# A change to a kernel

A Trainium2 kernel in Tile for eight cores. Each change is traced through the code before it is run; then its result is given, and at the end why.

## The inputs

From the reference program:

~~~python
D_MODEL = 1024
BATCH = 1
SEQ = 1024
DEPTH = 1
D_MIX = D_MODEL
GDN_HEADS = 4
GDN_HEAD_DIM = 128
GDN_WIDTH = GDN_HEADS * GDN_HEAD_DIM
POOL_WINDOWS = (2, 4, 8, 16)
POOL_GROUPS = len(POOL_WINDOWS)
POOL_WIDTH = D_MIX - GDN_WIDTH
POOL_GROUP_DIM = POOL_WIDTH // POOL_GROUPS
CONV_K = 4
CHUNK = 64
D_FF = ((8 * D_MODEL // 3 + 255) // 256) * 256
D_IN = 4 * GDN_WIDTH + 2 * GDN_HEADS + POOL_WIDTH
N_MOD = 9
EPS = 1e-6
kernel_name = "hybrid_gdn_pool_macaron_adaln"
_drawn_inputs = setup_float32
def setup_float32(seed: int = 0) -> dict:
    key = jax.random.key(0)
    ks = jax.random.split(key, 24)
    f32 = jnp.float32
    L, D = DEPTH, D_MODEL
    def nrm(k, shape, scale):
        return jax.random.normal(k, shape, f32) * scale
    def gain(k, shape):
        return 1.0 + 0.02 * jax.random.normal(k, shape, f32)
    dt = jnp.exp(jax.random.uniform(ks[11], (L, GDN_HEADS), f32, np.log(1e-3), np.log(1e-1)))
    return {
        "x": nrm(ks[0], (BATCH, SEQ, D), 1.0),
        "c": nrm(ks[1], (BATCH, D), 1.0),
        "w_ada": nrm(ks[2], (L, D, N_MOD * D), 0.5 * D ** -0.5),
        "b_ada": nrm(ks[3], (L, N_MOD * D), 0.01),
        "norm_ffn1": gain(ks[4], (L, D)),
        "ffn1_gate": nrm(ks[5], (L, D, D_FF), D ** -0.5),
        "ffn1_up": nrm(ks[6], (L, D, D_FF), D ** -0.5),
        "ffn1_down": nrm(ks[7], (L, D_FF, D), D_FF ** -0.5),
        "norm_mix": gain(ks[8], (L, D)),
        "w_in": nrm(ks[9], (L, D, D_IN), D ** -0.5),
        "conv_w": nrm(ks[10], (L, CONV_K, 3 * GDN_WIDTH), CONV_K ** -0.5),
        "a_log": jnp.log(jax.random.uniform(ks[12], (L, GDN_HEADS), f32, 1.0, 16.0)),
        "dt_bias": dt + jnp.log(-jnp.expm1(-dt)),
        "gdn_norm": gain(ks[13], (L, GDN_HEAD_DIM)),
        "pool_w": nrm(ks[14], (L, POOL_GROUPS, POOL_GROUP_DIM, POOL_GROUP_DIM), POOL_GROUP_DIM ** -0.5),
        "pool_scale": gain(ks[15], (L, POOL_WIDTH)),
        "w_out": nrm(ks[16], (L, D_MIX, D), D_MIX ** -0.5),
        "norm_ffn2": gain(ks[17], (L, D)),
        "ffn2_gate": nrm(ks[18], (L, D, D_FF), D ** -0.5),
        "ffn2_up": nrm(ks[19], (L, D, D_FF), D ** -0.5),
        "ffn2_down": nrm(ks[20], (L, D_FF, D), D_FF ** -0.5),
        "final_norm": gain(ks[21], (D,)),
    }
def setup_float32(seed=0):
    import zlib
    import numpy as np
    out = dict(_drawn_inputs(seed))
    spreads = {}
    factors = {'b_ada': 5.518,
     'norm_ffn1': 8.0,
     'norm_mix': 8.0,
     'a_log': 2.745,
     'gdn_norm': 38.744,
     'pool_scale': 28.714,
     'norm_ffn2': 40.699,
     'final_norm': 7.84}
    for name, (base, spread) in spreads.items():
        noise = np.random.default_rng([zlib.crc32(name.encode()), seed]).standard_normal(out[name].shape)
        drawn = base * np.exp(spread * noise) if base else spread * noise
        out[name] = __import__('jax').numpy.asarray(drawn.astype(out[name].dtype))
    for name, factor in factors.items():
        out[name] = (out[name] * factor).astype(out[name].dtype)
    return out
def setup_inputs():
    return {k: jnp.asarray(v).astype(jnp.bfloat16) for k, v in setup_float32(0).items()}
~~~

## The kernel

This version passes the check below. Parts that the changes do not touch are left out, as marked.

~~~python
import math
import concourse.bass as bass
from concourse import mybir
from concourse.libnrt import PhysicalAddress, get_dma_mask_from_physical, logical_to_physical_core_id
BF = mybir.dt.bfloat16
F32 = mybir.dt.float32
I32 = mybir.dt.int32
AF = mybir.ActivationFunctionType
ALU = mybir.AluOpType
AX = mybir.AxisListType
GROUPS = [list(range(8))]
ALL = ("core_a", "core_b", "hbm")
EPS = 1e-6
HL = 16
TE = 128 + HL
OW = 1026
# ... lines 17 to 19 left out
PRE = 132
# ... lines 21 to 37 left out
def _body(tc, nc, pid, ins, outs, cp, bp, aw, ap, wp, op, pp, pq):
    def bank(name, dtype=F32):
        return pp.tile([128, 512 if dtype == F32 else 1024], dtype, tag="bank", name=name)
    def bank2(name, dtype=F32):
        return pq.tile([128, 512 if dtype == F32 else 1024], dtype, tag="bank2", name=name)
    def H(t, h):
        return t[:, h * 128:(h + 1) * 128]
    def pv(t, n):
        return t.rearrange("p (h t) -> p h t", h=n)
    def W(name, shape, dtype, offset):
        return aw.tile(shape, dtype, name=name, offset=offset)
    def P(name, shape, dtype, offset):
        return ap.tile(shape, dtype, name=name, offset=offset)
    def exchange(out, in_, **kw):
        with tc.collective(replica_groups=GROUPS, shared_outs=[out], sems=1) as cc:
            (recv,) = cc.sems
            inc = cc.remote_dma_broadcast_einops(out, in_, remote_sem=recv, **kw)
            cc.wait_inc(recv, inc, acquire=[out])
    def dep(later, earlier, sync=True):
        tc.add_manual_dep(later.ins, earlier.ins.name, mybir.DependencyInfo(
            mybir.DependencyClass.Sync if sync else mybir.DependencyClass.NoSync, mybir.DependencyReason.DATA), reason="order")
# ... lines 59 to 64 left out
    def act_t(*a, **kw):
        ins_ = nc.scalar.activation(*a, **kw)
        dep(ins_, tab["load"], False)
        tab["users"].append(ins_)
        return ins_
# ... lines 70 to 132 left out
    ident = cp.tile([128, 128], BF, name="ident")
# ... lines 134 to 149 left out
    cs = cp.tile([128, 1], BF, name="cs")
# ... lines 151 to 155 left out
        ps = bank("ps_mod" + nm)
# ... lines 157 to 164 left out
    def modsum(lo, hi, every):
        i1 = nc.vector.tensor_reduce(modc[:, lo:hi], every[:].rearrange("p r f -> p f r"), axis=AX.X, op=ALU.add)
        nc.vector.tensor_tensor(modc[:, lo:hi], modc[:, lo:hi], vec[:, lo:hi], op=ALU.add)
        return i1
    sc = cp.tile([128, 3, 8], F32, name="sc")
    def scales(i, m, v):
        nc.vector.tensor_scalar(sc[:, i], modc[:, m * 8:m * 8 + 8], 1.0, None, op0=ALU.add)
        return nc.vector.tensor_tensor(sc[:, i], sc[:, i], vec[:, v:v + 8], op=ALU.mult)
    def warm(n, after=None, bk=None):
        ps = (bk or bank)("warm")
        mm = after
        for _ in range(n):
            m1 = nc.tensor.matmul(ps[:, 0:256], lhsT=ones[:], rhs=wsrc[:], start=True, stop=True)
            if mm is not None:
                dep(m1, mm, False)
            mm = m1
        return mm
# ... lines 182 to 193 left out
    def norm_half(hf):
        for i in range(hf * 4, hf * 4 + 4):
# ... lines 196 to 201 left out
            elif i % 2 == 0:
                i1 = nc.scalar.activation(junk[:], xt[:, i], AF.Square, accum_out=ss[:, i:i + 1])
                if hf == 1:
                    dep(i1, last["a"], False)
            else:
                i1 = nc.vector.scalar_tensor_tensor(junk[:], xt[:, i], 1.0, xt[:, i], op0=ALU.mult, op1=ALU.mult,
# ... lines 208 to 233 left out
    for _ in norm_half(0):
        pass
    lastv = last["v"]
    def gate_up(gt, ut, rhs, width, nm, place, recvs):
# ... lines 238 to 269 left out
        with tc.collective(replica_groups=GROUPS, shared_outs=[r_[:] for r_ in recvs], sems=3) as cc:
            sems = cc.sems
            incs = []
            for c in range(3):
                gate(c, 1)
                up(c, 1)
                incs.append(cc.remote_dma_broadcast_einops(recvs[c][:], acts[c][:], remote_sem=sems[c],
# ... lines 277 to 290 left out
    for _ in range(2):
# ... lines 292 to 306 left out
    tri = cp.tile([128, 128], BF, name="tri")
# ... lines 308 to 314 left out
    maskt = cp.tile([128, 128], F32, name="maskt")
# ... lines 316 to 327 left out
    lmask = cp.tile([128, 7, 128], BF, name="lmask")
# ... lines 329 to 334 left out
    flag = cp.tile([128, 1], F32, name="flag")
# ... lines 336 to 338 left out
    invc = cp.tile([128, 4, 128], F32, name="invc")
# ... lines 340 to 356 left out
    xoT = op.tile([128, 8, TE], BF, name="xoT")
    hm = cp.tile([128, 2, 8], F32, name="hm")
    everyb, _ = modpart(16, 40, "b", wadaA, 0)
# ... lines 360 to 362 left out
    dw = bp.tile([128, 8 * OW], BF, name="dw", tag="xt")
# ... lines 364 to 367 left out
        ps = bank2("ps_xo", BF)
# ... lines 369 to 371 left out
    ps = bank2("ps_xh", BF)
# ... lines 373 to 396 left out
    def norm_T(xT, w, si, shift, out, nm):
        ps = bank("ps_n" + nm)
        for j0, j1 in (JB if nm == "2" else [(0, 4), (4, 6), (6, 8)]):
            sq = wp.tile([128, 512], BF, name="sqn")
# ... lines 401 to 431 left out
    wadaB1 = dw[:, 6144:8192]
    wadaB2 = P("wadaB2", [128, 2048], BF, 41472)
# ... lines 434 to 455 left out
    ps = bank2("ps_ba")
# ... lines 457 to 463 left out
    act_t(ya[:], ya[:], AF.Exp, scale=-1.0)
    act_t(ya[:], ya[:], AF.Ln, bias=onec[:])
    sp = cp.tile([128, 8], F32, name="sp")
    nc.vector.scalar_tensor_tensor(sp[:], y[:], 0.0, ya[:], op0=ALU.max, op1=ALU.add)
    gg = cp.tile([128, 4], F32, name="gg")
    nc.vector.tensor_tensor(gg[:], sp[:, 4:8], nega[:], op=ALU.mult)
    gh = cp.tile([128, 2, 4], BF, name="gh")
    nc.vector.tensor_copy(gh[:, 0], gg[:])
    nc.vector.tensor_tensor(gh[:, 1], gg[:], gh[:, 0], op=ALU.subtract)
    ghn = cp.tile([128, 2, 4], BF, name="ghn")
    nc.vector.tensor_scalar(ghn[:], gh[:], -1.0, None, op0=ALU.mult)
    table("exp_and_others")
    beta = cp.tile([128, 4], F32, name="beta")
    act_t(beta[:], sp[:, 0:4], AF.Exp, scale=-1.0)
    pre = P("pre", [128, 12, PRE], BF, 16384)
    def run(gen):
        for _ in gen:
            pass
    def project(ch, bk, ev=None):
        ps = bk("ps_pj%d" % ch)
        for m in range(2):
            for k in range(8):
                mm = nc.tensor.matmul(ps[:, m * PRE:(m + 1) * PRE], lhsT=win[:, k, (ch + m) * 128:(ch + m + 1) * 128],
                                 rhs=h2T[:, k, TE - PRE:TE], start=(m == 0 and k == 0), stop=(m == 1 and k == 7))
                if m * k < 7:
                    yield mm
        src = ps[:, 0:2 * PRE].rearrange("p (m t) -> p m t", t=PRE)
        nc.vector.tensor_scalar(pre[:, ch:ch + 2, 0:4], src[:, :, 0:4], flag[:], None, op0=ALU.mult)
        (ev or nc.scalar.copy)(pre[:, ch:ch + 2, 4:PRE], src[:, :, 4:PRE])
        yield mm
    conv_last = [None]
    def conv(ch, bk, dst, n):
        ps = bk("ps_cv%d" % ch)
        for h in range(n):
            for t in range(4):
                mm = nc.tensor.matmul(H(ps, h), lhsT=diag[:, t * 12 + ch + h], rhs=pre[:, ch + h, t + 1:t + 129],
                                      start=(h == 0 and t == 0), stop=(h == n - 1 and t == 3))
                if h < n - 1 or t < 3:
                    yield mm
        th = wp.tile([128, 512], F32, name="ri")
        act_t(th[:, 0:n * 128], ps[:, 0:n * 128], AF.Tanh, scale=0.5)
        conv_last[0] = nc.vector.scalar_tensor_tensor(dst, th[:, 0:n * 128], 1.0, ps[:, 0:n * 128], op0=ALU.add, op1=ALU.mult)
        yield mm
    kS = P("kS", [128, 512], BF, 24672)
    qS = P("qS", [128, 512], BF, 25696)
    vS = P("vS", [128, 512], BF, 26720)
    for p in range(2):
# ... lines 511 to 516 stand in the diff
    for n in range(2):
        nc.tensor.matmul(ps[:, 4:8], lhsT=ones[:], rhs=gh[:, n], start=n == 0, stop=n == 1)
    tt = cp.tile([128, 12], F32, name="tt")
# ... lines 520 to 530 stand in the diff
    rk2 = cp.tile([128, 4], F32, name="rk2")
    ssk = cp.tile([128, 4], F32, name="ssk")
# ... lines 533 to 555 stand in the diff
        dep(i1, actd[p])
        nc.vector.reciprocal(rk2[:, h2], ssk[:, h2])
# ... lines 558 to 580 stand in the diff
    for p in range(2):
        run(project(8 + 2 * p, bank2))
    cdi = P("cdi", [128, 4, 128], BF, 23648)
    for h in range(4):
        nc.gpsimd.tensor_scalar(cdi[:, h], ident[:], et[:, 4 + h:5 + h], 0.0, op0=ALU.mult, op1=ALU.add)
    def g_keys():
        bg = nc.vector.scalar_tensor_tensor(bege[:], brk2[:], -1.0, et[:, 0:4], op0=ALU.mult, op1=ALU.mult)
        dep(bg, lastDT, False)
        ps = bank2("ps_kn", BF)
        for h in range(4):
            mm = nc.tensor.transpose(H(ps, h), H(kS, h), ident[:])
            if h < 3:
                yield mm
        for h in range(4):
            nc.vector.tensor_scalar(kd[:, h], H(ps, h), et[:, 8 + h:9 + h], None, op0=ALU.mult)
            nc.scalar.activation(ruw[:, h, 128:256], H(ps, h), AF.Identity, scale=bege[:, h:h + 1])
        yield mm
    rka = cp.tile([128, 4], F32, name="rka")
# ... lines 599 to 605 stand in the diff
        nc.vector.scalar_tensor_tensor(rka[:], rka[:], 0.5, beta[:], op0=ALU.mult, op1=ALU.mult)
        ps = bank2("ps_vn", BF)
        for h in range(4):
            mm = nc.tensor.transpose(H(ps, h), H(vS, h), ident[:])
# ... lines 610 to 641 stand in the diff
            for k in range(8):
                col = 2056 + (2 * q + m) * 128
                mm = nc.tensor.matmul(ps[:, m * TE:(m + 1) * TE], lhsT=win[:, k, col:col + 128],
                                      rhs=h2T[:, k, :], start=(m == 0 and k == 0), stop=(m == 1 and k == 7))
# ... lines 646 to 696 stand in the diff
    chain = [None]
    def seq(mm):
# ... lines 699 to 706 stand in the diff
    u = op.tile([128, 4, 128], BF, name="u")
    wn = op.tile([128, 4, 128], BF, name="wn")
    send1 = op.tile([128, 8, 192], BF, name="send1")
    s1v = send1[:].rearrange("p (h t) c -> p h t c", t=2)
    YG = op.tile([128, 2, 512], BF, name="YG")
    V = P("V", [128, 4, 128], BF, 33280)
    evac = (nc.scalar.copy, nc.vector.tensor_copy)
    def y_step(b):
        psy = []
# ... lines 716 to 722 stand in the diff
            Y = wp.tile([128, 256], BF, name="Y%d" % p)
# ... lines 724 to 751 stand in the diff
            seq(nc.tensor.matmul(H(ps, m), lhsT=H(L6T, 2 * p + m), rhs=H(Dn[p], m), start=m == 0, stop=False))
# ... lines 753 to 759 stand in the diff
            seq(nc.tensor.matmul(H(ps, m), lhsT=ident[:], rhs=H(YG[:, p], 2 + m), start=m == 0, stop=False))
# ... lines 761 to 768 stand in the diff
    cc = cm.__enter__()
    sem1, sem2 = cc.sems
    for p in range(2):
        h2 = slice(2 * p, 2 * p + 2)
        pa, pb = bank("ps_A"), bank("ps_B")
        for m in range(2):
            seq(nc.tensor.matmul(H(pa, m), lhsT=ident[:], rhs=cdi[:, 2 * p + m], start=m == 0, stop=False))
        for m in range(2):
            seq(nc.tensor.matmul(H(pa, m), lhsT=V[:, 2 * p + m], rhs=ruw[:, 2 * p + m, 128:256], start=False, stop=m == 1))
        for m in range(2):
            seq(nc.tensor.matmul(H(pb, m), lhsT=V[:, 2 * p + m], rhs=ruw[:, 2 * p + m, 0:128], start=m == 0, stop=m == 1))
        bv = pb[:, 0:256].rearrange("p (s v) -> p s v", v=64)
        if p == 0:
            nc.vector.tensor_copy(s1v[:, h2, 0, 0:128], pv(pa[:, 0:256], 2))
            nc.vector.tensor_copy(s1v[:, h2, 1, 0:128], s1v[:, h2, 0, 0:128])
            nc.scalar.copy(send1[:, 0:4, 128:192], bv)
        else:
            for t in range(2):
# ... lines 787 to 802 stand in the diff
        for m in range(2):
            seq(nc.tensor.matmul(H(pw2, m), lhsT=H(DT[p], m), rhs=ruw[:, 2 * p + m, 128:256], start=m == 0, stop=m == 1))
        for m in range(2):
# ... lines 806 to 814 stand in the diff
    wps = []
    WB = [(0, 4), (4, 6), (6, 8)]
    def w_part(ms, b, after=None):
        for m in ms:
            for d in range(*WB[b]):
                mm = nc.tensor.matmul(H(wps[b], d - WB[b][0]), lhsT=wo[:, m, d * 128:(d + 1) * 128], rhs=mix[:, m],
                                      start=(d == WB[b][0] and m == 4), stop=(d == WB[b][1] - 1 and m == 3))
                if after is not None:
                    dep(mm, after, False)
                    after = mm
        return mm
    zg = P("zg", [128, 512], BF, 19552)
    pz = bank2("ps_z")
    psq = bank2("ps_Q")
    qp = P("qp", [128, 512], BF, 28768)
    def z_part(m, after, k0, n=4):
        for k in range(k0, k0 + n):
            mm = nc.tensor.matmul(H(pz, m), lhsT=win[:, k, 1536 + m * 128:1536 + (m + 1) * 128],
                                  rhs=h2T[:, k, HL:TE], start=(m == 0 and k == 0), stop=(m == 3 and k == 7))
            if after is not None:
                dep(mm, after, False)
                after = mm
        if m == 3 and k0 == 4:
            th = wp.tile([128, 512], F32, name="ri")
            act_t(th[:], pz[:], AF.Tanh, scale=0.5)
            nc.vector.scalar_tensor_tensor(zg[:], th[:], 1.0, pz[:], op0=ALU.add, op1=ALU.mult)
        return after
    def q_part(after, n):
        for h in range(4):
            if n == 0:
                mm = nc.tensor.matmul(H(psq, h), lhsT=ident[:], rhs=H(qdT, h), start=h == 0, stop=False)
            else:
                mm = nc.tensor.matmul(H(psq, h), lhsT=wn[:, h], rhs=H(inT, h), start=False, stop=h == 3)
            dep(mm, after, False)
            after = mm
        if n == 1:
            nc.scalar.copy(qp[:], psq[:])
            table("natural_log_exp_and_others")
        return after
    def pool_part(after):
        ps = bank2("ps_pw")
        for g in range(4):
            mm = nc.tensor.matmul(H(ps, g), lhsT=pw[:, g], rhs=pld[:, g], start=g == 0, stop=g == 3)
            dep(mm, after, False)
            after = mm
# ... lines 860 to 885 stand in the diff
        return recv1[:, c, 128:192]
    def apply(out, lt, rhs, add, start=True, stop=True):
        seq(nc.tensor.matmul(out, lhsT=ident[:], rhs=add, start=start, stop=False))
        seq(nc.tensor.matmul(out, lhsT=lt, rhs=rhs, start=False, stop=stop))
    def zf(m, k0):
        chain[0] = z_part(m, chain[0], k0)
    pA = bank("ps_A4", BF)
    seq(nc.tensor.transpose(pA[:, 0:128], RT(4), ident[:]))
    nc.scalar.copy(A4[:], pA[:, 0:128])
# ... lines 895 to 901 stand in the diff
    ps = bank("ps_C")
    seq(nc.tensor.matmul(ps[:, 128:256], lhsT=RT(5), rhs=A4[:], start=True, stop=False))
# ... lines 904 to 910 stand in the diff
    ps = bank("ps_C")
# ... lines 912 to 931 stand in the diff
    nc.vector.memset(epsq[:], 512.0 * EPS * EPS)
    og = wp.tile([128, 512], F32, name="ri")
    for p in range(2):
        pp_ = slice(p * 256, (p + 1) * 256)
        pso = bank("ps_o")
        for m in range(2):
            dep(nc.tensor.matmul(H(pso, m), lhsT=u[:, 2 * p + m], rhs=H(inT, 2 * p + m), start=m == 0, stop=False), prev, False)
# ... lines 939 to 942 left out
        if p == 0:
            for ld in held[0:3]:
                dep(ld, mm)
        sq = wp.tile([128, 256], BF, name="sqk")
        nc.scalar.activation(sq[:], pso[:, 0:256], AF.Square)
        ps = bank("ps_on")
        nc.tensor.matmul(ps[:, 0:256], lhsT=ones[:], rhs=sqq[:, pp_], start=True, stop=False)
        laston = nc.tensor.matmul(ps[:, 0:256], lhsT=ones[:], rhs=sq[:], start=False, stop=True)
        ro = wp.tile([128, 256], F32, name="dn")
        act_t(ro[:], ps[:, 0:256], AF.Ln, scale=1.0 / 128, bias=epsq[:])
        act_t(ro[:], ro[:], AF.Exp, scale=-0.5)
        nc.vector.scalar_tensor_tensor(og[:, pp_], pso[:, 0:256], gcol[:], zg[:, pp_], op0=ALU.mult, op1=ALU.mult)
        nc.vector.tensor_tensor(mix[:, 2 * p:2 * p + 2].rearrange("p h t -> p (h t)"), og[:, pp_], ro[:], op=ALU.mult)
    oall = bp.tile([128, 8 * OW], BF, name="oall", tag="xt")[:].rearrange("p (r d) -> p r d", d=OW)
# ... lines 957 to 963 stand in the diff
    for b in (0, 2, 1):
        mm = w_part((2, 3), b, mm)
        for d in range(*WB[b]):
            po = H(wps[b], d - WB[b][0])
            if b == 2:
                t_ = P("x2s%d" % d, [128, 128], F32, 23552 + 512 * d)
                nc.scalar.activation(t_[:], po, AF.Identity, scale=modc[:, 40 + d:41 + d])
                nc.gpsimd.tensor_tensor(x2T[:, d], t_[:], x1T[:, d, HL:TE], op=ALU.add)
            else:
                nc.vector.scalar_tensor_tensor(x2T[:, d], po, modc[:, 40 + d:41 + d], x1T[:, d, HL:TE],
                                               op0=ALU.mult, op1=ALU.add)
# ... lines 975 to 977 left out
    for q in range(2):
        ps = bank("ps_x2")
        for k in range(4):
            mm = nc.tensor.transpose(H(ps, k), x2T[:, 4 * q + k], identf[:])
            dep(mm, last["nm"], False)
        dep(nc.scalar.copy(x2n[:, q * 512:(q + 1) * 512], ps[:]), last["na"], False)
    hinc = [cc.remote_dma_broadcast_einops(hall[q][:], h3[:, 4 * q:4 * q + 4].rearrange("p k t -> p (k t)"),
                                           remote_sem=cc.sems[q], repeat="R p f -> S p R f") for q in range(2)]
# ... lines 986 to 992 left out
    for nm, wt, bk in (("g", gl, bank), ("u", ul, bank2)):
# ... lines 994 to 1003 left out
    for b, n in ((0, 4), (1, 2)):
        sg = wp.tile([128, 512], BF, name="sg")
        act_t(sg[:, 0:n * 128], lps["g", b][:, 0:n * 128], AF.Silu)
# ... lines 1007 to 1010 left out
    for k in range(8):
        dep(nc.vector.tensor_scalar(m8d[:, k], ident[:], hm[:, 1, k:k + 1], None, op0=ALU.mult), last["nv"], False)
    m8b = P("m8b", [128, 1024], F32, 28672)
    for q in range(2):
        ps = bank("ps_m8")
# ... lines 1016 to 1032 left out
    for c in range(2):
# ... lines 1034 to 1042 left out
        incs.append(cc.remote_dma_broadcast_einops(rc2[c][:], act2[c][:], remote_sem=sems[c], rearrange="R p S f -> S p R f"))
# ... lines 1044 to 1050 left out
    def to_rank0(dst, src, sem):
        for arm in tc.SwitchCoreId([mybir.EngineType.Pool]):
            me = arm.logical % 8
            if me:
                to, mask = route(arm, me, 0)
                cc.remote_dma(dst(me), src, remote_sem=sem, pid=to.pnc, routing_id=to.rid, dma_engine_mask=mask)
# ... lines 1057 to 1062 left out
    prev = None
    for q, a in ((0, 0), (1, 0), (0, 1), (1, 1), (2, 0), (2, 1), (3, 0), (3, 1)):
# ... lines 1065 to 1072 left out
        prev = mm
# ... lines 1074 to 1082 left out
    act_t(rf, rf, AF.Ln, scale=1.0 / 1024, bias=epst[:])
    act_t(rf, rf, AF.Exp, scale=-0.5)
    for lo, hi in SENDS:
        to_rank0(lambda me: oall[:, me, lo:hi].bitcast(F32), x3g[:, lo:hi].bitcast(F32), sems[2])
# ... lines 1087 to 1098 left out
~~~

## The check

Each version is built for the chip and then run in the instruction-level simulator with its race detector on. The run must end, and the outputs must be finite and agree with the reference within bounds. A version can fail by a data race, a semaphore race, a deadlock, NaN or inf, wrong values, a read of memory that it has not written, or a refusal by the build. The simulator fills memory that was never written with NaN and refuses most reads of bytes that still belong to an earlier tile. Tile gives a tile its slot at its first write; tiles of one tag take their slots in the order in which the code first writes them, while other ready work may be reordered; a deadlock over slots is found when the kernel is built.

## Change 1, to the kernel above

~~~diff
--- before.py
+++ after.py
@@ -511,6 +511,19 @@
         run(project(4 + 2 * p, bank, nc.vector.tensor_copy))
     for p in range(2):
         run(conv(4 + 2 * p, bank, kS[:, p * 256:(p + 1) * 256], 2))
+    everyc = cp.tile([128, 8, 32], F32, name="everyc")
+    def g_mod():
+        n = 32
+        ps = bank2("ps_modc")
+        for j in range(n):
+            src = wadaB1[:, j * 128:(j + 1) * 128] if j < 16 else wadaB2[:, (j - 16) * 128:(j - 15) * 128]
+            mm = nc.tensor.matmul(ps[:, j:j + 1], lhsT=src, rhs=cs[:], start=True, stop=True)
+            if j < n - 1:
+                yield mm
+        partc = cp.tile([128, n], F32, name="partc")
+        nc.vector.tensor_copy(partc[:], ps[:, 0:n])
+        exchange(everyc[:], partc[:], repeat="R p f -> S p R f")
+        yield mm
     ps = bank2("ps_gc")
     for n in range(2):
         nc.tensor.matmul(ps[:, 0:4], lhsT=tri[:], rhs=gh[:, n], start=n == 0, stop=n == 1)
@@ -520,11 +533,13 @@
     nc.vector.tensor_copy(tt[:, 0:8], ps[:, 0:8])
     nc.vector.tensor_tensor(tt[:, 8:12], tt[:, 4:8], tt[:, 0:4], op=ALU.subtract)
     et = cp.tile([128, 12], F32, name="et")
-    act_t(et[:], tt[:], AF.Exp)
     bege = cp.tile([128, 4], F32, name="bege")
     decn = P("decn", [128, 512], BF, 21600)
     M = P("M", [128, 512], BF, 37376)
-    Lm = P("Lm", [128, 7, 512], BF, 30208)
+    Lm = P("Lm", [128, 6, 512], BF, 30208)
+    L6 = P("L6", [128, 512], BF, 36352)
+    def LV(b):
+        return L6 if b == 6 else Lm[:, b]
     kd = P("kd", [128, 4, 128], BF, 38400)
     ruw = P("ruw", [128, 4, 256], BF, 39424)
     brk2 = cp.tile([128, 4], F32, name="brk2")
@@ -533,23 +548,35 @@
     actd = []
     DT, Dn, psG = [None, None], [None, None], [None, None]
     idb = ident[:].unsqueeze(1).to_broadcast([128, 2, 128])
+    sqs, pdns = [], []
     for p in range(2):
+        sq = wp.tile([128, 256], BF, name="sqk")
+        sqs.append((sq, nc.scalar.activation(sq[:], kS[:, p * 256:(p + 1) * 256], AF.Square)))
         pdn = bank("ps_dn")
         for m in range(2):
             h = 2 * p + m
             for n in range(2):
                 nc.tensor.matmul(H(pdn, m), lhsT=gh[:, n, h:h + 1].to_broadcast([128, 128]), rhs=tri[:],
                                  start=m == 0 and n == 0, stop=False)
-                nc.tensor.matmul(H(pdn, m), lhsT=tri[:], rhs=ghn[:, n, h:h + 1].to_broadcast([128, 128]), start=False, stop=False)
             nc.tensor.matmul(H(pdn, m), lhsT=ident[:], rhs=masknb[:], start=False, stop=m == 1)
-        actd.append(act_t(decn[:, p * 256:(p + 1) * 256], pdn[:, 0:256], AF.Exp, scale=-1.0))
-        sq = wp.tile([128, 256], BF, name="sqk")
-        nc.scalar.activation(sq[:], kS[:, p * 256:(p + 1) * 256], AF.Square)
+        pdns.append(pdn)
         psG[p] = bank("ps_G")
         for m in range(2):
             nc.tensor.matmul(H(psG[p], m), lhsT=H(kS, 2 * p + m), rhs=H(kS, 2 * p + m), start=m == 0, stop=False)
         for m in range(2):
             nc.tensor.matmul(psG[p][:, 256 + m:257 + m], lhsT=H(sq, m), rhs=ones[:, 0:1], start=False, stop=m == 1)
+    for h in range(4):
+        ex = act_t(H(decn, h), H(pdns[h // 2], h % 2), AF.Exp, scale=-1.0, bias=tt[:, h:h + 1])
+        dep(ex, sqs[1][1], False)
+        if h % 2:
+            actd.append(ex)
+    act_t(et[:], tt[:], AF.Exp)
+    etb = cp.tile([128, 4], BF, name="etb")
+    nc.vector.tensor_copy(etb[:], et[:, 0:4])
+    def level(b, p, eng):
+        return eng.tensor_tensor(pv(LV(b)[:, p * 256:(p + 1) * 256], 2), pv(M[:, p * 256:(p + 1) * 256], 2),
+                                 lmask[:, b].unsqueeze(1).to_broadcast([128, 2, 128]), op=ALU.mult)
+    psl = [None, None]
     for p in range(2):
         h2 = slice(2 * p, 2 * p + 2)
         i1 = nc.vector.tensor_scalar(ssk[:, h2], psG[p][:, 256:258], 4.0 * EPS, None, op0=ALU.add)
@@ -558,23 +585,18 @@
         nc.vector.tensor_tensor(brk2[:, h2], rk2[:, h2], beta[:, h2], op=ALU.mult)
         for m in range(2):
             h = 2 * p + m
-            nc.vector.scalar_tensor_tensor(H(M, h), H(psG[p], m), brk2[:, h:h + 1], H(decn, h), op0=ALU.mult, op1=ALU.mult)
-    def level(b, p, eng):
-        return eng.tensor_tensor(pv(Lm[:, b, p * 256:(p + 1) * 256], 2), pv(M[:, p * 256:(p + 1) * 256], 2),
-                                 lmask[:, b].unsqueeze(1).to_broadcast([128, 2, 128]), op=ALU.mult)
-    psl = [None, None]
-    for p in range(2):
+            i2 = nc.vector.scalar_tensor_tensor(H(M, h), H(psG[p], m), brk2[:, h:h + 1], H(decn, h), op0=ALU.mult, op1=ALU.mult)
+            if p == 1 and m == 0:
+                dep(i2, dt0, False)
         level(0, p, nc.vector)
         psl[p] = bank("ps_L0", BF)
         for m in range(2):
             lastL0 = nc.tensor.transpose(H(psl[p], m), H(Lm[:, 0], 2 * p + m), ident[:])
-    for p in range(2):
         level(1, p, nc.vector)
         Dn[p] = wp.tile([128, 256], BF, name="Dn%d" % p)
         nc.vector.tensor_tensor(pv(Dn[p][:], 2), idb, pv(Lm[:, 0, p * 256:(p + 1) * 256], 2), op=ALU.subtract)
-    for p in range(2):
         DT[p] = wp.tile([128, 256], BF, name="DT%d" % p)
-        lastDT = nc.vector.tensor_tensor(pv(DT[p][:], 2), idb, pv(psl[p][:, 0:256], 2), op=ALU.subtract)
+        dt0 = lastDT = nc.vector.tensor_tensor(pv(DT[p][:], 2), idb, pv(psl[p][:, 0:256], 2), op=ALU.subtract)
     for b in range(2, 7):
         for p in range(2):
             lastl = level(b, p, nc.gpsimd)
@@ -599,7 +621,7 @@
     def g_values():
         rkb = cp.tile([128, 4], F32, name="rkb")
         nc.vector.tensor_scalar(rka[:].bitcast(I32), ssk[:].bitcast(I32), -0.5, float(0x5F3759DF), op0=ALU.mult, op1=ALU.add)
-        for _ in range(3):
+        for _ in range(2):
             nc.vector.tensor_tensor(rkb[:], rka[:], rka[:], op=ALU.mult)
             nc.vector.scalar_tensor_tensor(rkb[:], rkb[:], -0.5, ssk[:], op0=ALU.mult, op1=ALU.mult)
             nc.vector.scalar_tensor_tensor(rka[:], rkb[:], 1.5, rka[:], op0=ALU.add, op1=ALU.mult)
@@ -610,32 +632,24 @@
             if h < 3:
                 yield mm
         for h in range(4):
-            nc.scalar.activation(ruw[:, h, 0:128], H(ps, h), AF.Identity, scale=rka[:, h:h + 1])
+            nc.vector.tensor_scalar(ruw[:, h, 0:128], H(ps, h), rka[:, h:h + 1], None, op0=ALU.mult)
         yield mm
     L6T = P("L6T", [128, 512], BF, 37376)
+    nc.gpsimd.memset(L6T[:], 0.0)
     def g_last():
         ps = bank2("ps_L6", BF)
         for h in range(4):
-            mm = nc.tensor.transpose(H(ps, h), H(Lm[:, 6], h), ident[:])
+            mm = nc.tensor.transpose(H(ps, h), H(L6, h), ident[:])
             if h < 3:
                 yield mm
-        nc.scalar.activation(L6T[:], ps[:, 0:512], AF.Copy, scale=-1.0)
-        yield mm
-    everyc = cp.tile([128, 8, 32], F32, name="everyc")
-    def g_mod():
-        n = 32
-        ps = bank2("ps_modc")
-        for j in range(n):
-            src = wadaB1[:, j * 128:(j + 1) * 128] if j < 16 else wadaB2[:, (j - 16) * 128:(j - 15) * 128]
-            mm = nc.tensor.matmul(ps[:, j:j + 1], lhsT=src, rhs=cs[:], start=True, stop=True)
-            if j < n - 1:
-                yield mm
-        partc = cp.tile([128, n], F32, name="partc")
-        nc.vector.tensor_copy(partc[:], ps[:, 0:n])
-        exchange(everyc[:], partc[:], repeat="R p f -> S p R f")
+        nc.vector.tensor_scalar(L6T[0:64, :].rearrange("p (h t) -> p h t", t=128)[:, :, 64:128],
+                                ps[0:64, 0:512].rearrange("p (h t) -> p h t", t=128)[:, :, 64:128], -1.0, None, op0=ALU.mult)
         yield mm
     pT = P("pT", [128, 4, TE], F32, 27744)
     pld = dw[:, 7296:7808].rearrange("p (g t) -> p g t", t=128)
+    plv = [dw[:, 6144:7296].bitcast(F32).rearrange("p (g t) -> p g t", t=TE),
+           xoT[:].rearrange("p k t -> p (k t)").bitcast(F32).rearrange("p (g t) -> p g t", t=TE)]
+    pooled = P("pooled", [128, 4, 128], F32, 34304)
     def g_pool(q):
         ps = bank2("ps_p")
         for m in range(2):
@@ -646,51 +660,38 @@
                 if m * k < 7:
                     yield mm
         nc.scalar.copy(pT[:, 2 * q:2 * q + 2, :], ps[:, 0:2 * TE].rearrange("p (m t) -> p m t", t=TE))
-        if q == 0:
-            yield mm
-            return
-        i1 = nc.gpsimd.tensor_scalar(pT[:, :, 0:HL], pT[:, :, 0:HL], flag[:], 0.0, op0=ALU.mult, op1=ALU.add)
+        g0 = 2 * q
+        i1 = nc.gpsimd.tensor_scalar(pT[:, g0:g0 + 2, 0:HL], pT[:, g0:g0 + 2, 0:HL], flag[:], 0.0, op0=ALU.mult, op1=ALU.add)
         dep(i1, lastl, False)
         cur = pT
-        plv = [dw[:, 6144:7296].bitcast(F32).rearrange("p (g t) -> p g t", t=TE),
-               xoT[:].rearrange("p k t -> p (k t)").bitcast(F32).rearrange("p (g t) -> p g t", t=TE)]
         lo = 0
-        pooled = wp.tile([128, 512], F32, name="ri")[:].rearrange("p (g t) -> p g t", t=128)
-        for lvl in range(4):
+        for lvl in range(g0 + 2):
             sh = 1 << lvl
+            a = max(lvl, g0)
             nxt = plv[lvl % 2]
             lo += sh
-            nc.gpsimd.tensor_tensor(nxt[:, lvl:4, lo:TE], cur[:, lvl:4, lo:TE], cur[:, lvl:4, lo - sh:TE - sh], op=ALU.add)
-            nc.gpsimd.tensor_tensor(pooled[:, lvl], nxt[:, lvl, HL:TE], invc[:, lvl], op=ALU.mult)
+            nc.gpsimd.tensor_tensor(nxt[:, a:g0 + 2, lo:TE], cur[:, a:g0 + 2, lo:TE], cur[:, a:g0 + 2, lo - sh:TE - sh], op=ALU.add)
+            if lvl >= g0:
+                nc.gpsimd.tensor_tensor(pooled[:, lvl], nxt[:, lvl, HL:TE], invc[:, lvl], op=ALU.mult)
             cur = nxt
-        nc.gpsimd.tensor_tensor(pld, pooled, pT[:, :, HL:TE], op=ALU.subtract)
+        nc.gpsimd.tensor_tensor(pld[:, g0:g0 + 2], pooled[:, g0:g0 + 2], pT[:, g0:g0 + 2, HL:TE], op=ALU.subtract)
         yield mm
-    egcb = P("egcb", [128, 512], BF, 20576)
     dect = P("dect", [128, 512], BF, 22624)
     def g_decay():
-        pgc = bank2("ps_gcb")
+        ps = bank2("ps_dT", BF)
         for h in range(4):
-            for n in range(2):
-                mm = nc.tensor.matmul(H(pgc, h), lhsT=gh[:, n, h:h + 1].to_broadcast([128, 128]), rhs=tri[:], start=n == 0, stop=n == 1)
-                if h * n < 3:
-                    yield mm
-        for p in range(2):
-            dn = wp.tile([128, 256], F32, name="dn")
-            for m in range(2):
-                h = 2 * p + m
-                nc.vector.scalar_tensor_tensor(H(dn, m), H(pgc, h), tt[:, h:h + 1], maskt[:], op0=ALU.subtract, op1=ALU.add)
-            act_t(dect[:, p * 256:(p + 1) * 256], dn[:], AF.Exp)
-        act_t(egcb[:], pgc[:], AF.Exp)
+            mm = nc.tensor.transpose(H(ps, h), H(decn, h), ident[:])
+            if h < 3:
+                yield mm
+        nc.vector.tensor_tensor(pv(dect[:], 4), pv(ps[:, 0:512], 4), ident[:].unsqueeze(1).to_broadcast([128, 4, 128]), op=ALU.add)
         yield mm
     def side():
         yield from g_mod()
+        yield from g_keys()
         yield from g_pool(0)
         yield from conv(8, bank2, vS[:], 4)
+        yield from g_last()
         yield from g_pool(1)
-        yield from g_keys()
-        yield from g_last()
-        yield from g_values()
-        yield from g_decay()
         yield from project(0, bank2)
         yield from project(2, bank2)
     fill = side()
@@ -699,8 +700,12 @@
         if chain[0] is not None:
             dep(mm, chain[0], False)
         chain[0] = mm
+    pumped = [0]
+    def side_left():
+        return max(0, 32 + 16 + 16 + 8 - pumped[0])
     def pump(n):
         for _ in range(n):
+            pumped[0] += 1
             mm = next(fill, None)
             if mm is not None:
                 seq(mm)
@@ -716,7 +721,7 @@
         for p in range(2):
             ps = bank("ps_Y")
             for m in range(2):
-                seq(nc.tensor.matmul(H(ps, m), lhsT=H(Lm[:, b], 2 * p + m), rhs=H(DT[p], m), start=m == 0, stop=m == 1))
+                seq(nc.tensor.matmul(H(ps, m), lhsT=H(LV(b), 2 * p + m), rhs=H(DT[p], m), start=m == 0, stop=m == 1))
             psy.append(ps)
         Ys = []
         for p in range(2):
@@ -724,28 +729,37 @@
             nc.scalar.activation(Y[:], psy[p][:, 0:256], AF.Copy, scale=-1.0)
             Ys.append(Y)
         return Ys
+    def half(t, b, odd):
+        return t.rearrange("p (n two s) -> p n two s", two=2, s=1 << b)[:, :, odd, :]
+    def packed(t, b):
+        return t.rearrange("p (n s) -> p n s", s=1 << b)
+    def dt_step(pd, p, m, Y, b, start, stop):
+        o_ = packed(pd[:, m * 64:(m + 1) * 64], b)
+        if p == 1:
+            seq(nc.tensor.matmul(o_, lhsT=ident[:], rhs=half(H(DT[p], m), b, 1), start=start, stop=False))
+        seq(nc.tensor.matmul(o_, lhsT=H(Dn[p], m), rhs=half(H(Y, m), b, 1), start=start and p == 0, stop=stop))
+    def dt_new(pd, p, b):
+        new = half(DT[p][:], b, 1)
+        if p == 0:
+            return nc.vector.tensor_tensor(new, packed(pd[:, 0:128], b), new, op=ALU.add)
+        return nc.scalar.copy(new, packed(pd[:, 0:128], b))
     for b in range(1, 6):
         Ys = y_step(b)
-        pump(22 if b == 1 else 7)
+        pump(20 if b == 1 else 7)
         for p in range(2):
             pd = bank("ps_D")
             for m in range(2):
-                seq(nc.tensor.matmul(H(pd, 2 + m), lhsT=ident[:], rhs=H(Dn[p], m), start=m == 0, stop=False))
+                dt_step(pd, p, m, Ys[p], b, m == 0, False)
             for m in range(2):
-                seq(nc.tensor.matmul(H(pd, m), lhsT=H(Dn[p], m), rhs=H(Ys[p], m), start=False, stop=False))
-            for m in range(2):
-                seq(nc.tensor.matmul(H(pd, 2 + m), lhsT=H(Ys[p], m), rhs=H(Dn[p], m), start=False, stop=m == 1))
-            old = DT[p]
-            DT[p] = wp.tile([128, 256], BF, name="DT%d" % p)
-            def new_dt():
-                nc.vector.tensor_tensor(DT[p][:], pd[:, 0:256], old[:], op=ALU.add)
+                o_ = packed(pd[:, 128 + m * 64:192 + m * 64], b)
+                seq(nc.tensor.matmul(o_, lhsT=ident[:], rhs=half(H(Dn[p], m), b, 0), start=False, stop=False))
+                seq(nc.tensor.matmul(o_, lhsT=H(Ys[p], m), rhs=half(H(Dn[p], m), b, 0), start=False, stop=m == 1))
             if b < 5:
-                new_dt()
-            Dn[p] = wp.tile([128, 256], BF, name="Dn%d" % p)
-            evac[p](Dn[p][:], pd[:, 256:512])
+                dt_new(pd, p, b)
+            (nc.vector.tensor_copy, nc.scalar.copy)[p](half(Dn[p][:], b, 0), packed(pd[:, 128:256], b))
             if b == 5:
-                new_dt()
-        pump(22 if b == 1 else 8)
+                dt_new(pd, p, b)
+        pump(14 if b == 1 else 4)
     for p in range(2):
         ps = bank("ps_YG")
         for m in range(2):
@@ -753,7 +767,9 @@
         for m in range(2):
             seq(nc.tensor.matmul(H(ps, 2 + m), lhsT=H(Dn[p], m), rhs=kd[:, 2 * p + m], start=False, stop=m == 1))
         evac[p](YG[:, p], ps[:])
-    pump(6)
+    pump(side_left())
+    for mm in g_values():
+        seq(mm)
     for p in range(2):
         ps = bank("ps_V")
         for m in range(2):
@@ -761,8 +777,7 @@
         for m in range(2):
             seq(nc.tensor.matmul(H(ps, m), lhsT=H(YG[:, p], m), rhs=H(YG[:, p], 2 + m), start=False, stop=m == 1))
         evac[p](V[:, 2 * p:2 * p + 2], pv(ps[:, 0:256], 2))
-    Ys = y_step(6)
-    pump(4)
+    pump(6)
     recv1 = P("recv1", [128, 8, 192], BF, 41472)
     recv2 = P("recv2", [128, 8, 64], BF, 44544)
     cm = tc.collective(replica_groups=GROUPS, shared_outs=[recv1[:], recv2[:]], sems=2)
@@ -787,16 +802,22 @@
                 nc.scalar.copy(s1v[:, h2, t, 0:128], pv(pa[:, 0:256], 2))
             nc.vector.tensor_copy(send1[:, 4:8, 128:192], bv)
     inc1 = cc.remote_dma_broadcast_einops(recv1[:], send1[:], remote_sem=sem1, rearrange="R p S f -> S p R f")
+    Ys = y_step(6)
+    pump(1000)
     for p in range(2):
         pd = bank("ps_D")
         for m in range(2):
-            seq(nc.tensor.matmul(H(pd, m), lhsT=H(Dn[p], m), rhs=H(Ys[p], m), start=m == 0, stop=m == 1))
-        old = DT[p]
-        DT[p] = wp.tile([128, 256], BF, name="DT%d" % p)
-        nc.vector.tensor_tensor(DT[p][:], pd[:, 0:256], old[:], op=ALU.add)
-    pump(1000)
+            dt_step(pd, p, m, Ys[p], 6, m == 0, m == 1)
+        dt_new(pd, p, 6)
+    for mm in g_decay():
+        seq(mm)
     for mm in conv(0, bank2, qS[:], 4):
         seq(mm)
+    pe = bank("ps_eg")
+    for h in range(4):
+        seq(nc.tensor.matmul(H(pe, h), lhsT=etb[:, h:h + 1].to_broadcast([128, 128]), rhs=ident[:], start=h == 0, stop=h == 3))
+    qdT = P("qdT", [128, 512], BF, 21600)
+    nc.vector.tensor_tensor(qdT[:], qS[:], pe[:], op=ALU.mult)
     for p in range(2):
         h2 = slice(2 * p, 2 * p + 2)
         pu, pw2 = bank("ps_u1"), bank("ps_w1")
@@ -806,9 +827,6 @@
             seq(nc.tensor.matmul(H(pu, m), lhsT=H(DT[p], m), rhs=ruw[:, 2 * p + m, 0:128], start=m == 0, stop=m == 1))
         nc.vector.tensor_copy(wn[:, h2], pv(pw2[:, 0:256], 2))
         nc.scalar.copy(u[:, h2], pv(pu[:, 0:256], 2))
-    lastcv = chain[0]
-    qdT = P("qdT", [128, 512], BF, 21600)
-    nc.vector.tensor_tensor(qdT[:], qS[:], egcb[:], op=ALU.mult)
     mix = op.tile([128, 8, 128], BF, name="mix")
     gcol = cp.tile([128, 1], F32, name="gcol")
     nc.vector.tensor_scalar(gcol[:], vec[:, 100:101], 0.5, None, op0=ALU.mult)
@@ -860,26 +878,13 @@
         for g in range(4):
             nc.scalar.activation(mix[:, 4 + g], H(ps, g), AF.Identity, scale=vec[:, 96 + g:97 + g])
         return after
-    prev = z_part(0, lastcv, 0, 4)
-    ps = bank2("ps_KQ")
-    for h in range(4):
-        mm = nc.tensor.matmul(H(ps, h), lhsT=H(kS, h), rhs=H(qS, h), start=h == 0, stop=h == 3)
-        dep(mm, prev, False)
-        prev = mm
-    inT = P("inT", [128, 512], BF, 37376)
-    nc.vector.tensor_tensor(inT[:], ps[:], dect[:], op=ALU.mult)
-    sqq = P("sqq", [128, 512], BF, 27744)
-    nc.scalar.activation(sqq[:], qS[:], AF.Square, scale=0.128)
-    dep(modsum(40, 72, everyc), conv_last[0], False)
-    scales(2, 7, 88)
     S = P("S", [128, 8, 64], BF, 30208)
     nc.vector.memset(S[:, 0], 0.0)
     A4 = P("A4", [128, 128], BF, 31232)
     c45 = P("c45", [128, 320], BF, 31488)
     c456 = P("c456", [128, 192], BF, 32128)
-    chain[0] = z_part(0, prev, 4, 4)
     cc.wait_inc(sem1, inc1, acquire=[recv1[:]])
-    nc.gpsimd.tensor_copy(S[:, 1], recv1[:, 0, 128:192])
+    nc.scalar.copy(S[:, 1], recv1[:, 0, 128:192])
     def RT(c):
         return recv1[:, c, 0:128]
     def RB(c):
@@ -895,7 +900,9 @@
     ps = bank("ps_S")
     apply(ps[:, 0:64], RT(1), RB(0), RB(1))
     nc.vector.tensor_copy(S[:, 2], ps[:, 0:64])
-    zf(1, 0)
+    pkq = bank2("ps_KQ")
+    for h in range(4):
+        seq(nc.tensor.matmul(H(pkq, h), lhsT=H(kS, h), rhs=H(qS, h), start=h == 0, stop=h == 3))
     ps = bank("ps_S")
     apply(ps[:, 0:64], RT(2), S[:, 2], RB(2))
     nc.vector.tensor_copy(S[:, 3], ps[:, 0:64])
@@ -904,7 +911,7 @@
     seq(nc.tensor.matmul(ps[:, 0:128], lhsT=A4[:], rhs=RT(5), start=False, stop=False))
     apply(ps[:, 256:320], RT(5), RB(4), RB(5), start=False)
     nc.scalar.copy(c45[:], ps[:, 0:320])
-    zf(1, 4)
+    zf(0, 0)
     ps = bank("ps_S")
     apply(ps[:, 0:64], RT(3), S[:, 3], RB(3))
     nc.vector.tensor_copy(S[:, 4], ps[:, 0:64])
@@ -912,20 +919,24 @@
     seq(nc.tensor.matmul(ps[:, 0:128], lhsT=c45[:, 128:256], rhs=RT(6), start=True, stop=False))
     apply(ps[:, 128:192], RT(6), c45[:, 256:320], RB(6), start=False)
     nc.scalar.copy(c456[:], ps[:, 0:192])
-    zf(2, 0)
+    zf(0, 4)
     ps = bank("ps_S")
     apply(ps[:, 0:64], RT(4), S[:, 4], RB(4), stop=False)
     apply(ps[:, 64:128], c45[:, 0:128], S[:, 4], c45[:, 256:320], start=False, stop=False)
     apply(ps[:, 128:192], c456[:, 0:128], S[:, 4], c456[:, 128:192], start=False)
     nc.vector.tensor_copy(S[:, 5:8].rearrange("p c v -> p (c v)"), ps[:, 0:192])
-    zf(2, 4)
-    zf(3, 0)
-    zf(3, 4)
+    inT = P("inT", [128, 512], BF, 37376)
+    nc.vector.tensor_tensor(inT[:], pkq[:], dect[:], op=ALU.mult)
+    sqq = P("sqq", [128, 512], BF, 27744)
+    nc.scalar.activation(sqq[:], qS[:], AF.Square, scale=0.128)
+    for m in range(1, 4):
+        zf(m, 0)
+        zf(m, 4)
+    dep(modsum(40, 72, everyc), conv_last[0], False)
+    scales(2, 7, 88)
     prev = pool_part(q_part(q_part(chain[0], 0), 1))
     inc2 = cc.remote_dma_broadcast_einops(recv2[:], S[:], remote_sem=sem2, rearrange="R p S f -> S p R f")
     wps.extend([bank2("ps_w%d" % b) for b in range(3)])
-    for b in range(3):
-        prev = w_part((4, 5, 6, 7), b, prev)
     cc.wait_inc(sem2, inc2, acquire=[recv2[:]])
     cm.__exit__(None, None, None)
     epsq = cp.tile([128, 1], F32, name="epsq")
@@ -957,7 +968,8 @@
     hall = [W("hall%d" % q, [128, 8, 512], BF, 8192 * q) for q in range(2)]
     cm = tc.collective(replica_groups=GROUPS, shared_outs=[hall[0][:], hall[1][:]], sems=2)
     cc = cm.__enter__()
-    warm(12, laston)
+    for b in range(3):
+        laston = w_part((4, 5, 6, 7), b, laston)
     for b in range(3):
         mm = w_part((0, 1), b)
     x2T = P("x2T", [128, 8, 128], F32, 16384)
~~~

### Trace

**1. The diff, hunk by hunk.**
- `g_mod` and `everyc` move up; the body is unchanged.
- `Lm` shrinks to 6 levels (30208..36352) and a new `L6` takes 36352..37376; `LV(b)` chooses between them.
- The `ghn` matmuls leave `ps_dn`. `decn` becomes four Exps with `bias=tt[:, h:h+1]`, and both `ps_dn` stay live beside both `ps_G`. `etb` is new.
- Level 0/1, `Dn` and `DT` fold into one loop, with `dt0` ordering the second half.
- `g_values` does two Newton steps, and `ruw[..0:128]` is written by Vector.
- `L6T` is zeroed on GpSimd and only its 64x64 corner is written.
- `pooled` becomes a P tile at 34304; `g_pool` works per half.
- `g_decay` transposes `decn`; `egcb` goes.
- `side` is reordered; `pumped`/`side_left` are added.
- `DT`/`Dn` are updated in place by halves through `half`/`packed`.
- `y_step(6)` follows the first send. `ps_eg` is new, and `qdT`, `ps_KQ`, `inT`, `sqq`, `modsum` and the `w_part` of rows 4 to 7 move.

**2. `decn`.** Old exponent: minus (gc_j − gc_i + mask). Now `ps_dn` holds gc_j + mask, `scale=-1.0` negates it, and the bias adds gc_i = `tt[:, h]`, copied from `ps_gc` columns 0..3 (`lhsT=tri, rhs=gh`). The sums are equal. `tt` is written by Vector earlier in the code. The group opens at m=0, n=0 and closes on the m=1 `masknb` matmul.

**3. Can the bank slots cycle?** First writes: `dn`0, `G`0, `dn`1, `G`1, then `L0`0, `L0`1. With four slots, `L0`0 takes `dn`0, freed by Exps h=0,1. Those wait for `sqs[1]`, a Square of `kS` that needs at most the first `sqk` freed by `G`0's matmuls. Even three slots make no cycle. M of p=1 waits by `dep(i2, dt0, False)` on `dt0`, which needs only p=0's transposes. `dt0` is bound at the end of trip p=0, before trip p=1 names it.

**4. Does `pooled` overwrite live levels?** Its 4·128·4 = 2048 bytes cover 34304..36352, exactly levels 4 and 5 of `Lm`. Yields per part: `g_mod` 32, `g_keys` 4, `g_pool(0)` 8+7+1 = 16. Pumps: b=1 gives 34, b=2 reaches 45, the first of b=3 reaches 52 = 32+4+16. So the first write of `pooled` is traced in b=3, before `y_step(4)` and `y_step(5)` read those bytes. Tile grants the slot at that write only after the earlier tile's release, which depends on all its accessors, through `y_step(5)`. The question becomes a deadlock.

**5. Does `y_step(5)` need anything behind that GpSimd write?** The PE chain contains `g_pool`'s matmuls, whose bank is freed by `nc.scalar.copy(pT...)`, not by GpSimd. `conv(8)` uses `pre`; `g_last` uses `L6` and the `L6T` memset, traced before `side()`. `cdi` and the levels also come earlier. `DT`/`Dn` move on Vector and Scalar. `g_pool(1)`'s copy writes other columns of `pT`. No edge goes from `pooled` back to `y_step(5)`. The printed passing version had the same shape: `V` at 33280 was first written before `y_step(6)` read `Lm`. GpSimd simply runs late; `pool_part` reads `pld` far below.

**6. `L6T` before its reader.** The `ps_YG` loop reads `L6T` and `kd`, ahead of `pump(side_left())`. Pumped by then: 34 + 4·11 = 78. Needed through `g_last`: 32+4+16+16+4 = 72. Both are traced, and `side_left()` is 0. The memset takes M's bytes after all level readers. The corner, rows 0..63 and columns 64..127, is where a transposed lower-left block lands; the `half`/`packed` structure at b=6 uses the same geometry. The rest is zero by memset.

**7. `g_values` and `V`.** `vS` is finished at 68 of 78. `ruw[..0:128]` is next read by `ps_B`, after `for mm in g_values()`. Two Newton steps from the bit-trick start (about 3.4% error) give about 0.2%, then about 5e-6, far below the bf16 rounding of `ruw`.

**8. In-place halves, b=1.** s=2, so each head has 32 odd runs of 2, or 64 columns. `packed` of `pd[:, 0:64]` is [128, 32, 2], the same shape. Y = −L_bᵀ·DT lies in odd columns since L_bᵀ maps odd blocks to even rows and `DT` is block diagonal; the increment DnᵀY stays in odd columns. YᵀDn = −D·L·D fills even columns, so `half(Dn, b, 0)` suffices. For b=3, s=8 and n=8. For b=6, s=64, n=1, and `packed(pd[:, 0:128], 6)` is [128, 2, 64], matching `half(DT[p][:], 6, 1)`.

**9. Accumulation in `ps_D`.** p=0: the Dn·Y matmul has start at m=0 only. p=1: the identity has start at m=0 and the next has `start and p == 0`, false. Every later region in the bank finds its bits cleared by that one start, overwrites, then adds. The Trainium skill's PSUM page gives this as the working idiom: one `first_mm` per bank and disjoint columns. p=0 adds old `DT` on Vector; p=1 gets it through the identity matmul, so it is counted once each. Evacuations write `DT`/`Dn` after the matmuls that read them, an overlap Tile orders. Each bank has one reading engine.

**10. Pooling halves.** q=0: lvl 0 writes groups 0,1 from column 1, lvl 1 group 1 from 3. q=1: lvl 0..3 use a=2,2,2,3 with lo=1,3,7,15; reads start at lo−sh = 0,1,3,7, written by the level before. HL=16 exceeds 15. `plv[0]` covers `wadaB1`, last read by `g_mod`, traced earlier.

**11. `dect`, `qdT`.** `dect` is the transpose of `decn` plus identity. This is right if `masknb` masks the diagonal; its definition is left out, so it is not guessed. `M` itself does not decide it, since `lmask` follows. `qdT` reuses 21600 and is written after the last `decn` reader, `g_decay`. `ps_eg`: `etb` broadcast against `ident` gives exp(gc) by column in every row. Multiplying takes one PSUM and one SBUF input, which is legal. `egcb` has no reader left.

**12. Later moves.** `S[:, 1]` on Scalar reads `recv1` after its wait. `inT` follows `L6T`'s last reader; `sqq` at 27744 and `qp` follow `pT`'s release by the last pooling subtract. All Exp and Tanh uses precede `table("natural_log_exp_and_others")`. The moved `w_part` still starts each bank at m=4 and precedes m=0,1 per column; `ps_w` tiles are first written after `ps_pw`. `prev` is the last pool matmul. No semaphore or wait changes; `y_step(6)` reads `L6` and `DT` only.

**13. Weighing.** No certain fault was met. The riskiest new access is `pooled` over live `Lm` levels, closed by the slot at first write together with the `nc.scalar.copy(pT...)` evacuation, which keeps the PE chain free of GpSimd. What remains is the unseen diagonal of `masknb`, which would give wrong values if unmasked. The forecast is a pass.

Verdict before the run: it passes the check (chance of passing: 80 in 100).

### Result

The version passed the check.

## Why change 1 passed

A near version deadlocked:

~~~text
concourse.bass_interp.DeadlockException: Deadlock detected!
Tile S_1750 (needed by I-1751, InstMemset from kernel.py::874) is waiting for a slot of tag 'offset=30208 bytes=1024 bufs=1 align_bytes=32' of pool 'arena_p' (bufs=1); live tiles on the bytes of that tag's free slots: Lm_1187.
Tile V_1322 (needed by I-1588, InstTensorCopy from kernel.py::774) is waiting for a slot of tag 'offset=33280 bytes=1024 bufs=1 align_bytes=32' of pool 'arena_p' (bufs=1); live tiles on the bytes of that tag's free slots: Lm_1187.
If tiles on the same bytes must be live at the same time, give one of them other bytes, for example with offset= or a larger ring window.
[cut]
~~~

From that version to this one (the hunks that bear on the fault; 16 others are left out):

~~~diff
--- before.py
+++ after.py
@@ -535,9 +534,11 @@
     nc.vector.tensor_tensor(tt[:, 8:12], tt[:, 4:8], tt[:, 0:4], op=ALU.subtract)
     et = cp.tile([128, 12], F32, name="et")
-    act_t(et[:], tt[:], AF.Exp)
     bege = cp.tile([128, 4], F32, name="bege")
     decn = P("decn", [128, 512], BF, 21600)
     M = P("M", [128, 512], BF, 37376)
-    Lm = P("Lm", [128, 7, 512], BF, 30208)
+    Lm = P("Lm", [128, 6, 512], BF, 30208)
+    L6 = P("L6", [128, 512], BF, 36352)
+    def LV(b):
+        return L6 if b == 6 else Lm[:, b]
     kd = P("kd", [128, 4, 128], BF, 38400)
     ruw = P("ruw", [128, 4, 256], BF, 39424)
@@ -565,4 +566,16 @@
         for m in range(2):
             nc.tensor.matmul(psG[p][:, 256 + m:257 + m], lhsT=H(sq, m), rhs=ones[:, 0:1], start=False, stop=m == 1)
+    for h in range(4):
+        ex = act_t(H(decn, h), H(pdns[h // 2], h % 2), AF.Exp, scale=-1.0, bias=tt[:, h:h + 1])
+        dep(ex, sqs[1][1], False)
+        if h % 2:
+            actd.append(ex)
+    act_t(et[:], tt[:], AF.Exp)
+    etb = cp.tile([128, 4], BF, name="etb")
+    nc.vector.tensor_copy(etb[:], et[:, 0:4])
+    def level(b, p, eng):
+        return eng.tensor_tensor(pv(LV(b)[:, p * 256:(p + 1) * 256], 2), pv(M[:, p * 256:(p + 1) * 256], 2),
+                                 lmask[:, b].unsqueeze(1).to_broadcast([128, 2, 128]), op=ALU.mult)
+    psl = [None, None]
     for p in range(2):
         h2 = slice(2 * p, 2 * p + 2)
@@ -632,5 +640,5 @@
         ps = bank2("ps_L6", BF)
         for h in range(4):
-            mm = nc.tensor.transpose(H(ps, h), H(Lm[:, 6], h), ident[:])
+            mm = nc.tensor.transpose(H(ps, h), H(L6, h), ident[:])
             if h < 3:
                 yield mm
@@ -717,5 +722,5 @@
             ps = bank("ps_Y")
             for m in range(2):
-                seq(nc.tensor.matmul(H(ps, m), lhsT=H(Lm[:, b], 2 * p + m), rhs=H(DT[p], m), start=m == 0, stop=m == 1))
+                seq(nc.tensor.matmul(H(ps, m), lhsT=H(LV(b), 2 * p + m), rhs=H(DT[p], m), start=m == 0, stop=m == 1))
             psy.append(ps)
         Ys = []
~~~

The place that could most easily have broken is the moved `Ys = y_step(6)`. It now follows `inc1`, so on the `seq` chain its matmuls come behind the `ps_A` and `ps_B` matmuls, which read `V`. `V` occupies 33280..34304, inside `Lm`.

The near version had `Lm` with seven levels, 30208..37376, and that late `y_step(6)` read `Lm[:, 6]`. `V` could get its slot only after `Lm`'s last accessor, that accessor was queued behind `ps_A`, and `ps_A` needed `V`. The message names `V_1322` and `S_1750` waiting on `Lm_1187`. The message does not name the link through `y_step(6)` and the chain; it follows from the code, where no hunk shown moves that call, and `S` is likely blocked as a consequence.

Here `L6 = P("L6", [128, 512], BF, 36352)` takes the last level out, and `LV(b)` and `g_last` use it. `Lm` ends at 30208 + 6144 = 36352, and its last reader is `y_step(5)`, before `V` is first written.

The rule is that a tile gets its bytes only once the earlier tile's accessors are done; the check says that the slot is given at the first write, and the message shows that write waiting on a live tile. In the passing kernel before the change `V` also lay over a seven-level `Lm`, but there `y_step(6)` stood before `ps_A`, so no cycle closed.

On a chip. No chip run of this version is shown, and a pass in the simulator leaves that open.

The trace in hindsight. The forecast was right, but the closest risk was only half closed. Step 5 saw `V` over `Lm` in the earlier kernel, where `y_step(6)` preceded `ps_A`; it did not note that the move ends that protection. Step 12's "`y_step(6)` reads `L6`" is the fact that decides, stated without tying it to `V`.

False: step 12, "All Exp and Tanh uses precede": `act_t(ro[:], ro[:], AF.Exp, scale=-0.5)` follows that table switch; the set has exp as well, so nothing breaks. Step 10, "`plv[0]` covers `wadaB1`": it covers 6144:7296 of 6144:8192.

The pump counts 52, 72 and 78 recount. The slot count in step 3 is a guess. `masknb` in step 11 rested on left-out lines; the pass settles it for the simulator.

To carry over. When a reader of a multi-level tile is moved later on an ordered matmul chain, check every tile placed on the same bytes: if the chain needs one of them before that reader, the slots form a cycle unless the late-read part or the tile that the chain needs gets other bytes.
